# A change to a kernel

A Trainium2 kernel in raw Bass for eight cores. Each change is traced through the code before it is run; then its result is given, and at the end why.

## The inputs

From the reference program:

~~~python
D_MODEL = 1024
BATCH = 8
SEQ = 2048
DEPTH = 2
DEC_BATCH = 128
DEC_SEQ = 4
PAST_LEN = 16384
PAGE_SIZE = 128
EXPAND = 2
D_MIX = EXPAND * D_MODEL
D_A = D_MIX // 2
D_B = D_MIX - D_A
N_HEADS_A = 8
HEAD_DIM_A = D_A // N_HEADS_A
N_HEADS_B = 8
CONV_A_W = 31
CONV_B_W = 3
D_IN = 3 * D_A + 4 * D_B
RMS_EPS = 1e-6
LN_EPS = 1e-5
kernel_name = "hybrid_conformer_shortconv_decode_step"
def setup_inputs(seed: int = 0) -> dict:
    key = jax.random.key(seed)
    ks = jax.random.split(key, 14)
    f32 = jnp.float32
    x_prompt = jax.random.normal(ks[0], (BATCH, SEQ, D_MODEL), f32)
    x_sample = jax.random.normal(ks[1], (DEC_BATCH, DEC_SEQ, D_MODEL), f32)
    state_conv_a = 0.5 * jax.random.normal(ks[2], (DEPTH, DEC_BATCH, CONV_A_W - 1, D_A), f32)
    state_conv_b = 0.5 * jax.random.normal(ks[3], (DEPTH, DEC_BATCH, CONV_B_W - 1, D_B), f32)
    norm_g = 1.0 + 0.02 * jax.random.normal(ks[4], (DEPTH, D_MODEL), f32)
    w_in = jax.random.normal(ks[5], (DEPTH, D_MODEL, D_IN), f32) * D_MODEL ** -0.5
    conv_a_w = jax.random.normal(ks[6], (DEPTH, CONV_A_W, D_A), f32) * CONV_A_W ** -0.5
    conv_a_b = 0.01 * jax.random.normal(ks[7], (DEPTH, D_A), f32)
    ln_a_g = 1.0 + 0.02 * jax.random.normal(ks[8], (DEPTH, D_A), f32)
    ln_a_b = 0.01 * jax.random.normal(ks[9], (DEPTH, D_A), f32)
    conv_b_w = jax.random.normal(ks[10], (DEPTH, CONV_B_W, D_B), f32) * CONV_B_W ** -0.5
    w_out = jax.random.normal(ks[11], (DEPTH, D_MIX, D_MODEL), f32) * D_MIX ** -0.5
    final_g = 1.0 + 0.02 * jax.random.normal(ks[12], (D_MODEL,), f32)
    return {"x_prompt": x_prompt, "x_sample": x_sample,
            "state_conv_a": state_conv_a, "state_conv_b": state_conv_b,
            "norm_g": norm_g, "w_in": w_in, "conv_a_w": conv_a_w, "conv_a_b": conv_a_b,
            "ln_a_g": ln_a_g, "ln_a_b": ln_a_b, "conv_b_w": conv_b_w, "w_out": w_out,
            "final_g": final_g}
~~~

## The kernel

This version passes the check below. Parts that the changes do not touch are left out, as marked.

~~~python
from contextlib import ExitStack
import numpy as np
import concourse.bass as bass
import concourse.mybir as mybir
from concourse.bass_utils import run_bass_kernel_spmd
F32 = mybir.dt.float32
BF16 = mybir.dt.bfloat16
AF = mybir.ActivationFunctionType
ALU = mybir.AluOpType
N_CORES = 8
D = 1024
DEPTH = 2
SEQ = 2048
NS = 16
DS = 4
NSD = NS * DS
T = SEQ + NSD
KC = 8
WA = 31
WB = 3
RMS_EPS = 1e-6
LN_EPS = 1e-5
BLOCKS = [(0, 424), (424, 424), (848, 424), (1272, 424), (1696, 416)]
NB = len(BLOCKS)
BW = 424
NPL = SEQ - BLOCKS[-1][0]
# ... lines 27 to 39 stand in the diff
class Res:
    __slots__ = ("name", "w", "r")
    def __init__(self, name):
        self.name = name
        self.w = None
        self.r = []
class Op:
    __slots__ = ("eng", "fn", "deps", "idx", "sig", "cnt", "chan", "name")
class Prog:
    ENGS = ("pe", "act", "dve", "pool", "sp")
    def __init__(self):
        self.ops = {e: [] for e in self.ENGS}
        self.chan_ops = {}
    def op(self, eng, fn, reads=(), writes=(), chan=None, name="", relaxed=()):
        if not RELAX_INPLACE:
            relaxed = ()
        o = Op()
        o.eng, o.fn, o.chan, o.name = eng, fn, chan, name
        o.sig = False
        o.cnt = 0
        o.idx = len(self.ops[eng])
        deps = set()
        for r in reads:
            if r.w is not None and not (r in relaxed and r.w.eng == eng and r.w.chan is None):
                deps.add(r.w)
        for w in writes:
            rel = w in relaxed
            if w.w is not None and not (rel and w.w.eng == eng and w.w.chan is None):
                deps.add(w.w)
            for x in w.r:
                if not (rel and x.eng == eng and x.chan is None):
                    deps.add(x)
        deps.discard(o)
        keep = []
        for d in deps:
            if d.chan is None and chan is None and d.eng == eng:
                if eng == "pe":
                    continue
                if o.idx - d.idx > K_SAME:
                    continue
            keep.append(d)
            d.sig = True
        o.deps = keep
        for r in reads:
            r.r.append(o)
        for w in writes:
            w.w = o
            w.r = []
        self.ops[eng].append(o)
        if chan is not None:
            self.chan_ops.setdefault(chan, []).append(o)
        return o
    def emit(self, nc, block, sems, chan_sems, final_waits):
# ... lines 93 to 104 left out
        def run(eng_name):
            def body(e):
                waited = {}
                for o in self.ops[eng_name]:
                    need = {}
                    for d in o.deps:
                        s = chan_sems[d.chan] if d.chan is not None else sems[d.eng]
# ... lines 112 to 117 left out
                    ins = o.fn(e)
                    if o.chan is not None:
                        ins.then_inc(chan_sems[o.chan], 16)
                    elif o.sig:
                        ins.then_inc(sems[eng_name], 1)
                if eng_name == "sp":
                    for ch in final_waits:
                        e.wait_ge(chan_sems[ch], chan_total[ch])
            return body
        block.tensor(run("pe"))
        block.scalar(run("act"))
        block.vector(run("dve"))
        block.gpsimd(run("pool"))
        block.sync(run("sp"))
def build_nc():
    nc = bass.Bass("TRN2", target_bir_lowering=False)
    P = Prog()
    es = ExitStack()
    def din(name, shape, dt=F32):
        return nc.dram_tensor(name, list(shape), dt, kind="ExternalInput").ap()
    def dout(name, shape, dt=F32):
        return nc.dram_tensor(name, list(shape), dt, kind="ExternalOutput").ap()
    xT = din("xT", [128, KC, T])
    w_in_r = din("w_in_r", [DEPTH, 56, 128, 1024])
    w_out_r = din("w_out_r", [DEPTH, 16, 128, 1024])
# ... lines 143 to 149 stand in the diff
    y_fm = dout("y_fm", [128, KC, T])
    oa_p = dout("oa_p", [128, DEPTH, 8, WA - 1])
    ob_p = dout("ob_p", [128, DEPTH, 8, WB - 1])
    oa_copy = dout("oa_copy", [DEPTH, NS, WA - 1 - DS, D])
    oa_new = dout("oa_new", [128, DEPTH, 8, NSD])
    ob_new = dout("ob_new", [128, DEPTH, 8, NSD])
    def sb(name, shape, dt):
        return es.enter_context(nc.sbuf_tensor(name, list(shape), dt))
# ... lines 158 to 182 stand in the diff
    ones_v = sb("ones_v", [128, 128], BF16)
    ones_n = sb("ones_n", [128, 128], BF16)
    vecs = sb("vecs_sb", [128, 72], F32)
    cbias = sb("cbias", [128, 16], F32)
    cw_a = sb("cw_a_sb", [128, DEPTH, 8, 4 * NG], F32)
    cw_b = sb("cw_b_sb", [128, DEPTH, 8, WB], F32)
    psum = es.enter_context(nc.psum_tensor("ps", [128, 8, 512], F32))
    R = Res
    x_r = [[R(f"x{k}_{b}") for b in range(NB)] for k in range(KC)]
    h_r = [[R(f"h{k}_{b}") for b in range(NB)] for k in range(KC)]
    y_r = [[R(f"y{k}_{b}") for b in range(NB)] for k in range(4)]
# ... lines 194 to 203 stand in the diff
    d2_r = [R("d20"), R("d21")]
    cb_r = [R("cb0"), R("cb1")]
    th_r = [R(f"th{i}") for i in range(NTH)]
    sz_r = [R(f"sz{i}") for i in range(NSZ)]
    rstd_r = [R("rstd0"), R("rstd1")]
    tt_r = [R("tt0"), R("tt1")]
    acc_r = [R("acc0"), R("acc1")]
    oa_r = [R(f"oa{j}") for j in range(8)]
    ob_r = [R(f"ob{j}") for j in range(8)]
    hista_r, histb_r = R("hista"), R("histb")
    vecs_r, cmat_r, cwa_r, cwb_r = R("vecs"), R("cmat"), R("cwa"), R("cwb")
    ones_r = R("ones")
    cbias_r = R("cbias")
    bank_r = [R(f"bank{i}") for i in range(8)]
    class Rot:
        def __init__(self, ids):
            self.ids = list(ids)
            self.i = 0
        def next(self):
# ... lines 223 to 235 stand in the diff
        return name
    ch_c = [chan(f"const{i}") for i in range(5)]
    ch_x = [[chan(f"x{b}_{q}") for q in range(4)] for b in range(NB)]
# ... lines 239 to 245 stand in the diff
    ch_copy = chan("copy")
    def bank(i, n):
        return psum[:, i, 0:n]
    for b, (c0, n) in enumerate(BLOCKS):
        for q in range(4):
            P.op("sp", (lambda e, c0=c0, n=n, q=q: e.dma_start(out=x_sb[:, 2 * q:2 * q + 2, c0:c0 + n], in_=xT[:, 2 * q:2 * q + 2, c0:c0 + n])),
                 writes=[x_r[2 * q][b], x_r[2 * q + 1][b]], chan=ch_x[b][q])
    P.op("act", lambda e: e.dma_start(out=vecs[:], in_=vecs_d), writes=[vecs_r], chan=ch_c[0])
# ... lines 254 to 266 stand in the diff
            for j in range(4 * half, 4 * half + 4):
                for c in (8 + j, j, 16 + j):
                    wseq.append(w_in_r[l, c])
            for kk in range(4):
                wseq.append(w_out_r[l, 4 * half + kk])
        for half in range(2):
            for j in range(4 * half, 4 * half + 4):
                for c in (48 + j, 24 + j, 32 + j, 40 + j):
                    wseq.append(w_in_r[l, c])
            for kk in range(4):
                wseq.append(w_out_r[l, 8 + 4 * half + kk])
    wstate = {"loaded": 0, "next": 0}
    def w_prefetch(upto):
        while wstate["loaded"] < min(upto, len(wseq)):
# ... lines 281 to 287 stand in the diff
        wstate["next"] += k
        w_prefetch(start + NW)
        return [(start + i) % NW for i in range(k)]
    def mm_group(bk, n, pairs, reads):
        def fn(e):
            ins = None
            for i, (l_, r_) in enumerate(pairs):
# ... lines 295 to 307 stand in the diff
                out=sq[:, s, :, 0:n], in_=x_sb[:, 2 * kp:2 * kp + 2, c0:c0 + n], func=AF.Square)),
                reads=[x_r[2 * kp][b], x_r[2 * kp + 1][b]], writes=[sq_r[s]])
            def fn(e, s=s, kp=kp):
                ins = None
                for i in range(2):
                    ins = e.matmul(bank(bk, n), lhsT=ones_s[:], rhs=sq[:, s, i, 0:n],
# ... lines 314 to 333 stand in the diff
                    tile_ap, tres = th_t[:, oi, 0:n], th_r[oi]
                else:
# ... lines 336 to 348 stand in the diff
                pairs = [(wsl[:, slots[kk], m * 128:(m + 1) * 128], y_sb[:, kk, c0:c0 + n]) for kk in range(4)]
                mm_group(bk, n, pairs, reads=[w_r[s] for s in slots] + [y_r[kk][b] for kk in range(4)])
# ... lines 351 to 384 stand in the diff
                for q in range(4):
# ... lines 386 to 428 stand in the diff
        cbc = cbias[:, s["l"] * 8 + s["j"]:s["l"] * 8 + s["j"] + 1]
        P.op("dve", (lambda e: e.scalar_tensor_tensor(out=tt_t[:, it, 0:n], in0=bank(bd, n), scalar=cbc, in1=rstd_t[:, t, 0:n],
                                                      op0=ALU.add, op1=ALU.mult)),
             reads=[bank_r[bd], rstd_r[t], cbias_r], writes=[tt_r[it]])
    def st_silu(s):
        n, it, o = BLOCKS[s["b"]][1], s["tt"], s["l"] * 8 + s["j"]
        gcol, bcol = vecs[:, 32 + o:33 + o], vecs[:, 48 + o:49 + o]
        P.op("act", (lambda e: e.activation(out=tt_t[:, it, 0:n], in_=tt_t[:, it, 0:n], func=AF.Silu, scale=gcol, bias=bcol)),
             reads=[tt_r[it], vecs_r], writes=[tt_r[it]])
    def st_y(s):
        b, it, isz = s["b"], s["tt"], s["sz"]
        c0, n = BLOCKS[b]
# ... lines 441 to 490 stand in the diff
                op0=ALU.add, op1=ALU.mult)),
                reads=[bank_r[bv], th_r[ith]], writes=[oa_r[j]])
        rp = rot_rep.next()
        rn = npr + 4 * (NG - 1)
        for q in range(4):
            def fn(e, q=q):
                u = ubuf[32 * q:32 * q + 32, c0:c0 + rn]
                src = bass.AP(u.tensor, u.offset, [list(u.ap[0]), [1, 4], [1, rn]])
# ... lines 499 to 520 stand in the diff
        P.op("sp", (lambda e: e.dma_start(out=oa_new[:, l], in_=oa_t[:, :, WA - 1:])), reads=oa_r, chan=ch_oa)
    def b_hist(l, j):
        P.op("dve", (lambda e: e.tensor_copy(vbuf[:, VS:VS + (WB - 1) * NS], histb[:, l, j, :])),
             reads=[histb_r], writes=[vh_r])
    def b_step(l, j, b, slots):
        c0, n = BLOCKS[b]
        jj = j % 4
        last = b == NB - 1
        npr = NPL if last else n
        s_zb, s_gb, s_gc, s_hb = slots
        bzb = pool_all.next()
        proj(s_zb, b, bzb)
        if b == 0:
            b_hist(l, j)
        isz = rot_sz.next()
        P.op("act", (lambda e: e.activation(out=sz_t[:, isz, 0:n], in_=bank(bzb, n), func=AF.Silu)),
             reads=[bank_r[bzb]], writes=[sz_r[isz]])
        bgb = pool_all.next()
        proj(s_gb, b, bgb)
        P.op("dve", (lambda e: e.tensor_tensor(out=sz_t[:, isz, 0:n], in0=bank(bgb, n), in1=sz_t[:, isz, 0:n], op=ALU.mult)),
             reads=[bank_r[bgb], sz_r[isz]], writes=[sz_r[isz]])
        bgc = pool_all.next()
        proj(s_gc, b, bgc)
        igc = rot_th.next()
        P.op("act", (lambda e: e.activation(out=th_t[:, igc, 0:n], in_=bank(bgc, n), func=AF.Copy)),
             reads=[bank_r[bgc]], writes=[th_r[igc]])
        bhb = pool_all.next()
        proj(s_hb, b, bhb)
        P.op("dve", (lambda e: e.tensor_tensor(out=vbuf[:, VH + c0:VH + c0 + npr], in0=bank(bhb, npr), in1=th_t[:, igc, 0:npr], op=ALU.mult)),
             reads=[bank_r[bhb], th_r[igc]], writes=[v_r[b]])
        if last:
            P.op("dve", (lambda e: e.tensor_tensor(out=vbuf[:, VS + (WB - 1) * NS:VW], in0=psum[:, bhb, npr:n], in1=th_t[:, igc, npr:n], op=ALU.mult)),
                 reads=[bank_r[bhb], th_r[igc]], writes=[vs_r])
            P.op("dve", (lambda e: e.tensor_tensor(out=ob_t[:, j, :], in0=psum[:, bhb, npr - (WB - 1):n], in1=th_t[:, igc, npr - (WB - 1):n], op=ALU.mult)),
                 reads=[bank_r[bhb], th_r[igc]], writes=[ob_r[j]])
        parts = [(0, npr, lambda k: vbuf[:, c0 + k:c0 + k + npr], [v_r[b], (v_r[b - 1] if b else vpad_r)])]
        if last:
            parts.append((npr, n, lambda k: vbuf[:, VS + NS * k:VS + NS * k + NSD], [vs_r, vh_r]))
        iac = rot_acc.next()
        for a0, a1, vsl, creads in parts:
            for k in range(WB):
                wcol = cw_b[:, l, j, k:k + 1]
                if k == 0:
                    P.op("dve", (lambda e, a0=a0, a1=a1, vsl=vsl, wcol=wcol: e.tensor_scalar_mul(out=acc[:, iac, a0:a1], in0=vsl(0), scalar1=wcol)),
                         reads=creads + [cwb_r], writes=[acc_r[iac]])
                else:
                    P.op("dve", (lambda e, a0=a0, a1=a1, vsl=vsl, wcol=wcol, k=k: e.scalar_tensor_tensor(
                        out=acc[:, iac, a0:a1], in0=vsl(k), scalar=wcol, in1=acc[:, iac, a0:a1], op0=ALU.mult, op1=ALU.add)),
                        reads=creads + [cwb_r, acc_r[iac]], writes=[acc_r[iac]])
        P.op("dve", (lambda e: e.tensor_tensor(out=y_sb[:, jj, c0:c0 + n], in0=acc[:, iac, 0:n], in1=sz_t[:, isz, 0:n], op=ALU.mult)),
             reads=[acc_r[iac], sz_r[isz]], writes=[y_r[jj][b]])
    def b_finish(l):
# ... lines 573 to 625 stand in the diff
        sem_ctx[e] = es.enter_context(nc.semaphore(f"s_{e}"))
    chan_sems = {c: es.enter_context(nc.semaphore(f"c_{c}")) for c in chans}
    block = es.enter_context(nc.Block())
    P.emit(nc, block, sem_ctx, chan_sems, final_waits)
    es.close()
    return nc
_NC_CACHE = {}
def _get_nc():
    if "nc" not in _NC_CACHE:
        _NC_CACHE["nc"] = build_nc()
    return _NC_CACHE["nc"]
def _prep_shared(norm_g, w_in, conv_a_w, conv_a_b, ln_a_g, ln_a_b, conv_b_w, w_out, final_g):
    f = np.float32
    w_in_r = np.ascontiguousarray(
        np.asarray(w_in, f).reshape(DEPTH, KC, 128, 56, 128).transpose(0, 3, 2, 1, 4)).reshape(DEPTH, 56, 128, 1024)
    w_out_r = np.ascontiguousarray(np.asarray(w_out, f).reshape(DEPTH, 16, 128, 1024))
    wpad = np.concatenate([np.zeros((DEPTH, 1, D), f), np.asarray(conv_a_w, f)], axis=1)
    cw_a = np.ascontiguousarray(
        wpad.reshape(DEPTH, NG, 4, 8, 4, 32).transpose(5, 2, 0, 3, 1, 4)).reshape(128, DEPTH, 8, 4 * NG)
    cw_b = np.ascontiguousarray(np.asarray(conv_b_w, f).reshape(DEPTH, WB, 8, 128).transpose(3, 0, 2, 1))
    def pv(v):
        return np.asarray(v, f).reshape(-1, 8, 128).transpose(2, 0, 1).reshape(128, -1)
    vecs = np.ascontiguousarray(np.concatenate(
        [pv(norm_g), pv(conv_a_b), pv(ln_a_g), pv(ln_a_b), pv(np.asarray(final_g, f)[None])], axis=1))
    cmat = np.zeros((128, 160), f)
    cmat[:, 0:128] = np.eye(128, dtype=f) - f(1.0 / 128)
    cmat[:, 128:160] = 0.5 * np.repeat(np.eye(32, dtype=f), 4, axis=0)
    return dict(w_in_r=w_in_r, w_out_r=w_out_r, cw_a=cw_a, cw_b=cw_b, vecs=vecs, cmat=cmat)
def kernel(x_prompt, x_sample, state_conv_a, state_conv_b, norm_g, w_in, conv_a_w, conv_a_b,
           ln_a_g, ln_a_b, conv_b_w, w_out, final_g):
    f = np.float32
    nc = _get_nc()
    shared = _prep_shared(norm_g, w_in, conv_a_w, conv_a_b, ln_a_g, ln_a_b, conv_b_w, w_out, final_g)
    x_prompt = np.asarray(x_prompt, f)
    x_sample = np.asarray(x_sample, f)
    state_conv_a = np.asarray(state_conv_a, f)
    state_conv_b = np.asarray(state_conv_b, f)
    in_maps = []
    for c in range(N_CORES):
        xs = x_sample[NS * c:NS * (c + 1)].transpose(1, 0, 2).reshape(NS * DS, D)
        xt = np.concatenate([x_prompt[c], xs], axis=0)
# ... lines 667 to 673 stand in the diff
        in_maps.append(m)
    res = run_bass_kernel_spmd(nc, in_maps, core_ids=list(range(N_CORES)))
    y_prompt = np.empty((N_CORES, SEQ, D), f)
    y_sample = np.empty((N_CORES * NS, DS, D), f)
    na_p = np.empty((DEPTH, N_CORES, WA - 1, D), f)
    nb_p = np.empty((DEPTH, N_CORES, WB - 1, D), f)
    na_s = np.empty((DEPTH, N_CORES * NS, WA - 1, D), f)
    nb_s = np.empty((DEPTH, N_CORES * NS, WB - 1, D), f)
    for c in range(N_CORES):
        r = res.results[c]
        yfm = np.asarray(r["y_fm"], f)
        ytm = yfm.transpose(2, 1, 0).reshape(T, D)
        y_prompt[c] = ytm[:SEQ]
        y_sample[NS * c:NS * (c + 1)] = ytm[SEQ:].reshape(DS, NS, D).transpose(1, 0, 2)
        oap = np.asarray(r["oa_p"], f)
        na_p[:, c] = oap.transpose(1, 3, 2, 0).reshape(DEPTH, WA - 1, D)
        obp = np.asarray(r["ob_p"], f)
        nb_p[:, c] = obp.transpose(1, 3, 2, 0).reshape(DEPTH, WB - 1, D)
        na_s[:, NS * c:NS * (c + 1), :WA - 1 - DS] = np.asarray(r["oa_copy"], f)
        oan = np.asarray(r["oa_new"], f).reshape(128, DEPTH, 8, DS, NS)
        na_s[:, NS * c:NS * (c + 1), WA - 1 - DS:] = oan.transpose(1, 4, 3, 2, 0).reshape(DEPTH, NS, DS, D)
# ... lines 695 to 697 left out
~~~

## The check

Each version is built for the chip and then run in the instruction-level simulator with its race detector on. The run must end, and the outputs must be finite and agree with the reference within bounds. A version can fail by a data race, a semaphore race, a deadlock, NaN or inf, wrong values, a read of memory that it has not written, or a refusal by the build. The simulator fills memory that was never written with NaN and refuses most reads of bytes that still belong to an earlier tile. The race detector takes semaphore waits and drains, with what follows from them, as order. Queue order serves between TensorE's matmuls and transposes, except in the row-tile case below; on another engine it does not order a compute instruction's write after an earlier compute instruction's read, whatever the distance. It also counts as data races, when nothing orders them, two engines on one PSUM bank and 32-partition quadrant, reads included; two matmuls from different row tiles of one tiling mode into one bank and quadrant; and two Pool instructions in which different Q7 cores both read or both write the same 16 partitions, the cores being counted from each operand's start partition. A wait on an engine's compute instruction covers its earlier compute instructions. Most reads of SBUF or PSUM bytes last written under another tensor's name are refused, padding included.

## Change 1, to the kernel above

~~~diff
--- before.py
+++ after.py
@@ -27,13 +27,12 @@
 NW = 9
 UP = 31
 UHN = (WA - 1) * NS
-USW = NS * (WA + DS)
+USW = NS * (WA - 1 + DS)
 NG = 8
 RW = BW + 4 * (NG - 1)
-RSW = NSD * NG
-NR = 3
-VH = 2
-VS = VH + SEQ
+NR = 4
+VH = UP
+VS = UP + SEQ
 VW = VS + NS * (WB - 1 + DS)
 K_SAME = 3
 RELAX_INPLACE = False
@@ -143,7 +142,7 @@
     cw_a_d = din("cw_a", [128, DEPTH, 8, 4 * NG])
     cw_b_d = din("cw_b", [128, DEPTH, 8, WB])
     vecs_d = din("vecs", [128, 72])
-    hist_a_d = din("hist_a", [128, DEPTH, 8, UHN])
+    hist_a_d = din("hist_a", [128, DEPTH, 8, UHN + WA])
     hist_b_d = din("hist_b", [128, DEPTH, 8, (WB - 1) * NS])
     sa_orig = din("sa_orig", [DEPTH, NS, WA - 1, D])
     cmat_d = din("cmat", [128, 160])
@@ -158,25 +157,29 @@
     x_sb = sb("x_sb", [128, KC, T], F32)
     h_sb = sb("h_sb", [128, KC, T], BF16)
     y_sb = sb("y_sb", [128, 4, T], BF16)
-    ubuf = sb("ubuf", [128, UP + SEQ], BF16)
+    ubuf = sb("ubuf", [128, VW], BF16)
+    vbuf = ubuf
     usam = sb("usam", [128, USW], BF16)
     rep = sb("rep", [128, NR, 4, RW], BF16)
-    reps = sb("reps", [128, 4, RSW], BF16)
-    vbuf = sb("vbuf", [128, VW], BF16)
     wsl = sb("wsl", [128, NW, 1024], BF16)
     wc = sb("wc", [128, 2, 4 * NG, 32], BF16)
     sq = sb("sq", [128, 2, 2, BW], BF16)
     d2 = sb("d2", [128, 2, BW], BF16)
     cb = sb("cb", [128, 2, BW], BF16)
-    NTH, NSZ = 2, 5
+    NTH, NSZ, NRR = 2, 6, 2
     th_t = sb("th_t", [128, NTH, BW], F32)
     sz_t = sb("sz_t", [128, NSZ, BW], F32)
     rstd_t = sb("rstd_t", [128, 2, BW], F32)
     tt_t = sb("tt_t", [128, 2, BW], F32)
-    acc = sb("acc", [128, 2, BW], F32)
+    acc_f = sb("acc", [128, 32 * WA], F32)
+    acc = acc_f[:, 0:2 * BW].rearrange("p (a n) -> p a n", a=2)
+    prod = acc_f[:, 0:32 * WA].rearrange("p (n k) -> p n k", k=WA)
+    cbs = sb("cbs", [128, NSD], BF16)
+    rr_t = sb("rr_t", [128, NRR, BW], F32)
+    cmat16 = sb("cmat16", [128, 128], BF16)
     oa_t = sb("oa_t", [128, 8, WA - 1 + NSD], F32)
     ob_t = sb("ob_t", [128, 8, WB - 1 + NSD], F32)
-    hista = sb("hista", [128, UHN], F32)
+    hista = sb("hista", [128, UHN + WA], F32)
     histb = sb("histb", [128, DEPTH, 8, (WB - 1) * NS], F32)
     cmat = sb("cmat_sb", [128, 160], F32)
     ones_s = sb("ones_s", [128, 128], BF16)
@@ -194,10 +197,11 @@
     u_r = [R(f"u{b}") for b in range(NB)]
     us_r, uh_r = R("usam"), R("uhist")
     rep_r = [R(f"rep{i}") for i in range(NR)]
-    reps_r = R("reps")
-    v_r = [R(f"v{b}") for b in range(NB)]
+    v_r = u_r
+    cbs_r, cm16_r = R("cbs"), R("cm16")
+    rr_r = [R(f"rr{i}") for i in range(NRR)]
     vs_r, vh_r = R("vsam"), R("vhist")
-    pad_r, vpad_r = R("pad"), R("vpad")
+    pad_r = vpad_r = R("pad")
     w_r = [R(f"w{i}") for i in range(NW)]
     wc_r = [R("wc0"), R("wc1")]
     sq_r = [R("sq0"), R("sq1")]
@@ -223,13 +227,11 @@
             v = self.ids[self.i % len(self.ids)]
             self.i += 1
             return v
-    pool_a = Rot([0, 1, 2])
-    pool_c = Rot([5, 6, 7])
+    pool_o = Rot(range(4))
     pool_all = Rot(range(8))
-    VARB = 3
     rot_th, rot_sz, rot_sq = Rot(range(NTH)), Rot(range(NSZ)), Rot(range(2))
     rot_d2, rot_cb, rot_acc, rot_rep = Rot(range(2)), Rot(range(2)), Rot(range(2)), Rot(range(NR))
-    rot_rs, rot_tt = Rot(range(2)), Rot(range(2))
+    rot_rr, rot_tt = Rot(range(NRR)), Rot(range(2))
     chans = []
     def chan(name):
         chans.append(name)
@@ -239,7 +241,6 @@
     ch_w = [chan(f"w{i}") for i in range(NW)]
     ch_hista = chan("hista")
     ch_rep = [chan(f"rep{i}") for i in range(NR)]
-    ch_reps = chan("reps")
     ch_out = [chan(f"out{i}") for i in range(NTH + NSZ)]
     ch_oa = chan("oa")
     ch_ob = chan("ob")
@@ -254,13 +255,10 @@
     P.op("act", lambda e: e.dma_start(out=cmat[:], in_=cmat_d), writes=[cmat_r], chan=ch_c[1])
     P.op("act", lambda e: e.dma_start(out=cw_a[:], in_=cw_a_d), writes=[cwa_r], chan=ch_c[2])
     P.op("act", lambda e: e.dma_start(out=cw_b[:], in_=cw_b_d), writes=[cwb_r], chan=ch_c[3])
-    P.op("act", lambda e: e.dma_start(out=histb[:], in_=hist_b_d), writes=[histb_r], chan=ch_c[4])
     P.op("dve", lambda e: e.memset(ones_s[:], 1.0 / D), writes=[ones_r])
     P.op("dve", lambda e: e.memset(ones_v[:], 1.0 / 128), writes=[ones_r])
     P.op("dve", lambda e: e.memset(ones_n[:], -1.0 / 128), writes=[ones_r])
     P.op("dve", lambda e: e.memset(ubuf[:, 0:UP], 0.0), writes=[pad_r])
-    P.op("dve", lambda e: e.memset(usam[:, 0:NS], 0.0), writes=[pad_r])
-    P.op("dve", lambda e: e.memset(vbuf[:, 0:VH], 0.0), writes=[vpad_r])
     wseq = []
     for l in range(DEPTH):
         for half in range(2):
@@ -281,7 +279,7 @@
             i = wstate["loaded"]
             s = i % NW
             P.op("pool", (lambda e, i=i, s=s: e.dma_start(out=wsl[:, s, :], in_=wseq[i])),
-                 writes=[w_r[s]], chan=ch_w[s], name=f"wload{i}")
+                 reads=([x_r[7][3 if i < 6 else 4]] if 3 <= i < NW else []), writes=[w_r[s]], chan=ch_w[s], name=f"wload{i}")
             wstate["loaded"] += 1
     def w_get_batch(k):
         start = wstate["next"]
@@ -295,13 +293,18 @@
                 ins = e.matmul(bank(bk, n), lhsT=l_, rhs=r_, start=(i == 0), stop=(i == len(pairs) - 1))
             return ins
         P.op("pe", fn, reads=reads, writes=[bank_r[bk]])
-    def proj(slot, b, bk):
+    def proj(slot, b, bk, by_k=False):
         c0, n = BLOCKS[b]
+        if by_k:
+            for k in range(KC):
+                P.op("pe", (lambda e, k=k: e.matmul(bank(bk, n), lhsT=wsl[:, slot, k * 128:(k + 1) * 128], rhs=h_sb[:, k, c0:c0 + n],
+                                                    start=(k == 0), stop=(k == KC - 1))),
+                     reads=[w_r[slot], h_r[k][b]], writes=[bank_r[bk]])
+            return
         mm_group(bk, n, [(wsl[:, slot, k * 128:(k + 1) * 128], h_sb[:, k, c0:c0 + n]) for k in range(KC)],
                  reads=[w_r[slot]] + [h_r[k][b] for k in range(KC)])
-    def rms_stats(b, pl):
+    def rms_stats(b, bk):
         c0, n = BLOCKS[b]
-        bk = pl.next()
         for kp in range(4):
             s = rot_sq.next()
             P.op("act", (lambda e, s=s, kp=kp: e.activation(
@@ -314,20 +317,20 @@
                                    start=(kp == 0 and i == 0), stop=(kp == 3 and i == 1))
                 return ins
             P.op("pe", fn, reads=[sq_r[s], ones_r], writes=[bank_r[bk]])
-        rs = rot_rs.next()
-        P.op("act", (lambda e: e.activation(out=rstd_t[:, rs, 0:n], in_=bank(bk, n), func=AF.Ln, bias=RMS_EPS)),
-             reads=[bank_r[bk]], writes=[rstd_r[rs]])
-        P.op("act", (lambda e: e.activation(out=rstd_t[:, rs, 0:n], in_=rstd_t[:, rs, 0:n], func=AF.Exp, scale=-0.5)),
-             reads=[rstd_r[rs]], writes=[rstd_r[rs]])
+        rs = rot_rr.next()
+        P.op("act", (lambda e: e.activation(out=rr_t[:, rs, 0:n], in_=bank(bk, n), func=AF.Ln, bias=RMS_EPS)),
+             reads=[bank_r[bk]], writes=[rr_r[rs]])
+        P.op("act", (lambda e: e.activation(out=rr_t[:, rs, 0:n], in_=rr_t[:, rs, 0:n], func=AF.Exp, scale=-0.5)),
+             reads=[rr_r[rs]], writes=[rr_r[rs]])
         return rs
-    def rms_apply(gcol0, b, rs, final=False):
+    def rms_apply(gcol0, b, rs, final=False, ks=range(KC)):
         c0, n = BLOCKS[b]
-        for k in range(KC):
+        for k in ks:
             if not final:
                 P.op("dve", (lambda e, k=k: e.scalar_tensor_tensor(
                     out=h_sb[:, k, c0:c0 + n], in0=x_sb[:, k, c0:c0 + n], scalar=vecs[:, gcol0 + k:gcol0 + k + 1],
-                    in1=rstd_t[:, rs, 0:n], op0=ALU.mult, op1=ALU.mult)),
-                    reads=[x_r[k][b], rstd_r[rs], vecs_r], writes=[h_r[k][b]])
+                    in1=rr_t[:, rs, 0:n], op0=ALU.mult, op1=ALU.mult)),
+                    reads=[x_r[k][b], rr_r[rs], vecs_r], writes=[h_r[k][b]])
             else:
                 oi = (b * KC + k) % (NTH + NSZ)
                 if oi < NTH:
@@ -336,13 +339,12 @@
                     tile_ap, tres = sz_t[:, oi - NTH, 0:n], sz_r[oi - NTH]
                 P.op("dve", (lambda e, k=k, tile_ap=tile_ap: e.scalar_tensor_tensor(
                     out=tile_ap, in0=x_sb[:, k, c0:c0 + n], scalar=vecs[:, gcol0 + k:gcol0 + k + 1],
-                    in1=rstd_t[:, rs, 0:n], op0=ALU.mult, op1=ALU.mult)),
-                    reads=[x_r[k][b], rstd_r[rs], vecs_r], writes=[tres])
+                    in1=rr_t[:, rs, 0:n], op0=ALU.mult, op1=ALU.mult)),
+                    reads=[x_r[k][b], rr_r[rs], vecs_r], writes=[tres])
                 P.op("sp", (lambda e, k=k, tile_ap=tile_ap: e.dma_start(out=y_fm[:, k, c0:c0 + n], in_=tile_ap)),
                      reads=[tres], chan=ch_out[oi])
-    def out_round(pl, hook=None, after=None):
+    def out_round(pl, hook=None):
         slots = w_get_batch(4)
-        rs_of = {}
         for b, (c0, n) in enumerate(BLOCKS):
             for m in range(KC):
                 bk = pl.next()
@@ -351,34 +353,35 @@
                 P.op("dve", (lambda e, bk=bk, m=m, c0=c0, n=n: e.tensor_tensor(
                     out=x_sb[:, m, c0:c0 + n], in0=x_sb[:, m, c0:c0 + n], in1=bank(bk, n), op=ALU.add)),
                     reads=[bank_r[bk], x_r[m][b]], writes=[x_r[m][b]])
-                if hook is not None and m % 2 == 1:
-                    hook()
-                if after is not None and m == 3 and b >= 2:
-                    after[1](b - 2, rs_of[b - 2])
-            if after is not None and b >= 1:
-                rs_of[b - 1] = after[0](b - 1)
-        if after is not None:
-            after[1](NB - 2, rs_of[NB - 2])
-            rs_of[NB - 1] = after[0](NB - 1)
-            after[1](NB - 1, rs_of[NB - 1])
+                if hook is not None:
+                    hook(b, m)
     def a_head_prep(l, j):
         s = j % 2
         P.op("dve", (lambda e: e.tensor_tensor(
             out=wc[:, s, :, :], in0=cmat[:, 128:160].unsqueeze(1).broadcast_to([128, 4 * NG, 32]),
             in1=cw_a[:, l, j, :].unsqueeze(2).broadcast_to([128, 4 * NG, 32]), op=ALU.mult)),
             reads=[cmat_r, cwa_r], writes=[wc_r[s]])
+    def a_hist_load(l, j):
+        P.op("sp", (lambda e: e.dma_start(out=hista[:], in_=hist_a_d[:, l, j])), writes=[hista_r], chan=ch_hista)
     def a_hist(l, j):
-        P.op("sp", (lambda e: e.dma_start(out=hista[:], in_=hist_a_d[:, l, j])), writes=[hista_r], chan=ch_hista)
-        P.op("dve", (lambda e: e.tensor_scalar_mul(out=usam[:, NS:NS + UHN], in0=hista[:], scalar1=2.0)),
+        P.op("dve", (lambda e: e.tensor_scalar_mul(out=usam[:, 0:UHN], in0=hista[:, 0:UHN], scalar1=2.0)),
              reads=[hista_r], writes=[uh_r])
-    q_conv, q_mean, q_var, q_tt, q_silu, q_y = [], [], [], [], [], []
+    def a_samp(hf):
+        t0 = 32 * hf
+        def win(e):
+            u = usam[:, t0:t0 + 32]
+            return bass.AP(u.tensor, u.offset, [list(u.ap[0]), [1, 32], [NS, WA]])
+        P.op("dve", (lambda e: e.scalar_tensor_tensor(
+            out=prod[:, :, :], in0=win(e), scalar=0.5, in1=hista[:, UHN:UHN + WA].unsqueeze(1).broadcast_to([128, 32, WA]),
+            op0=ALU.mult, op1=ALU.mult)),
+            reads=[us_r, uh_r, hista_r], writes=acc_r)
+        P.op("dve", (lambda e: e.tensor_reduce(out=cbs[:, t0:t0 + 32], in_=prod[:, :, :], axis=mybir.AxisListType.X, op=ALU.add)),
+             reads=acc_r, writes=[cbs_r])
     def st_conv(s):
         l, j, b = s["l"], s["j"], s["b"]
-        c0, n = BLOCKS[b]
-        last = b == NB - 1
-        npr = NPL if last else n
+        npr = NPL if b == NB - 1 else BLOCKS[b][1]
         ms, rp = j % 2, s["rep"]
-        s["bd"] = bd = pool_c.next()
+        bd = s["bd"]
         def fn(e):
             ins = None
             for m in range(NG):
@@ -386,43 +389,39 @@
                     w = wc[:, ms, 4 * m + q, :]
                     ins = e.matmul(psum[32 * q:32 * q + 32, bd, 0:npr], lhsT=w, rhs=rep[:, rp, q, 4 * m:4 * m + npr],
                                    start=(m == 0), stop=False, tile_position=(0, 32 * q), skip_group_check=True)
-                if last:
-                    for q in range(4):
-                        w = wc[:, ms, 4 * m + q, :]
-                        ins = e.matmul(psum[32 * q:32 * q + 32, bd, npr:n], lhsT=w, rhs=reps[:, q, NSD * m:NSD * m + NSD],
-                                       start=False, stop=False, tile_position=(0, 32 * q), skip_group_check=True)
             return ins
-        P.op("pe", fn, reads=[wc_r[ms], rep_r[rp]] + ([reps_r] if last else []), writes=[bank_r[bd]])
+        P.op("pe", fn, reads=[wc_r[ms], rep_r[rp]], writes=[bank_r[bd]])
         s["cb"] = ic = rot_cb.next()
-        P.op("dve", (lambda e: e.tensor_copy(cb[:, ic, 0:n], bank(bd, n))), reads=[bank_r[bd]], writes=[cb_r[ic]])
+        P.op("dve", (lambda e: e.tensor_copy(cb[:, ic, 0:npr], bank(bd, npr))), reads=[bank_r[bd]], writes=[cb_r[ic]])
     def st_mean(s):
         n, bd, ic = BLOCKS[s["b"]][1], s["bd"], s["cb"]
-        P.op("pe", (lambda e: e.matmul(bank(bd, n), lhsT=ones_n[:], rhs=cb[:, ic, 0:n], start=False, stop=True, skip_group_check=True)),
-             reads=[cb_r[ic], ones_r], writes=[bank_r[bd]])
+        last = s["b"] == NB - 1
+        npr = NPL if last else n
+        def fn(e):
+            ins = e.matmul(bank(bd, npr), lhsT=ones_n[:], rhs=cb[:, ic, 0:npr], start=False, stop=True, skip_group_check=True)
+            if last:
+                ins = e.matmul(psum[:, bd, npr:n], lhsT=cmat16[:], rhs=cbs[:], start=False, stop=True, skip_group_check=True)
+            return ins
+        P.op("pe", fn, reads=[cb_r[ic], ones_r] + ([cbs_r, cm16_r] if last else []), writes=[bank_r[bd]])
         s["d2"] = i2 = rot_d2.next()
         cbc = cbias[:, s["l"] * 8 + s["j"]:s["l"] * 8 + s["j"] + 1]
         P.op("act", (lambda e: e.activation(out=d2[:, i2, 0:n], in_=bank(bd, n), func=AF.Square, bias=cbc)),
              reads=[bank_r[bd], cbias_r], writes=[d2_r[i2]])
-    def st_var(pair):
+    def st_var(pair, vb):
         nn = [BLOCKS[s["b"]][1] for s in pair]
         for t, s in enumerate(pair):
-            n = nn[t]
-            mm_group(VARB + t, n, [(ones_v[:], d2[:, s["d2"], 0:n])], reads=[d2_r[s["d2"]], ones_r])
+            mm_group(vb + t, nn[t], [(ones_v[:], d2[:, s["d2"], 0:nn[t]])], reads=[d2_r[s["d2"]], ones_r])
+            s["rs"] = t
         n = min(nn)
-        if len(pair) == 2 and nn[0] == nn[1]:
-            P.op("act", (lambda e: e.activation(out=rstd_t[:, :, 0:n], in_=psum[:, VARB:VARB + 2, 0:n], func=AF.Ln, bias=LN_EPS)),
-                 reads=[bank_r[VARB], bank_r[VARB + 1]], writes=rstd_r)
-            P.op("act", (lambda e: e.activation(out=rstd_t[:, :, 0:n], in_=rstd_t[:, :, 0:n], func=AF.Exp, scale=-0.5)),
-                 reads=rstd_r, writes=rstd_r)
-        else:
-            for t, s in enumerate(pair):
-                P.op("act", (lambda e, t=t, n=nn[t]: e.activation(out=rstd_t[:, t, 0:n], in_=bank(VARB + t, n), func=AF.Ln, bias=LN_EPS)),
-                     reads=[bank_r[VARB + t]], writes=[rstd_r[t]])
-            for t, s in enumerate(pair):
-                P.op("act", (lambda e, t=t, n=nn[t]: e.activation(out=rstd_t[:, t, 0:n], in_=rstd_t[:, t, 0:n], func=AF.Exp, scale=-0.5)),
-                     reads=[rstd_r[t]], writes=[rstd_r[t]])
-        for t, s in enumerate(pair):
-            s["rs"] = t
+        P.op("act", (lambda e: e.activation(out=rstd_t[:, :, 0:n], in_=psum[:, vb:vb + 2, 0:n], func=AF.Ln, bias=LN_EPS)),
+             reads=[bank_r[vb], bank_r[vb + 1]], writes=rstd_r)
+        for t in range(2):
+            if nn[t] > n:
+                P.op("act", (lambda e, t=t: e.activation(out=rstd_t[:, t, n:nn[t]], in_=psum[:, vb + t, n:nn[t]], func=AF.Ln, bias=LN_EPS)),
+                     reads=[bank_r[vb + t]], writes=[rstd_r[t]])
+        n = max(nn)
+        P.op("act", (lambda e: e.activation(out=rstd_t[:, :, 0:n], in_=rstd_t[:, :, 0:n], func=AF.Exp, scale=-0.5)),
+             reads=rstd_r, writes=rstd_r)
     def st_tt(s):
         n, bd, t = BLOCKS[s["b"]][1], s["bd"], s["rs"]
         s["tt"] = it = rot_tt.next()
@@ -441,50 +440,36 @@
         jj = s["j"] % 4
         P.op("dve", (lambda e: e.tensor_tensor(out=y_sb[:, jj, c0:c0 + n], in0=tt_t[:, it, 0:n], in1=sz_t[:, isz, 0:n], op=ALU.mult)),
              reads=[tt_r[it], sz_r[isz]], writes=[y_r[jj][b]])
-    def hook_g():
-        if len(q_var) >= 2:
-            pair = [q_var.pop(0), q_var.pop(0)]
-            st_var(pair)
-            q_tt.extend(pair)
-    def hook_v():
-        while q_y:
-            st_y(q_y.pop(0))
-        if q_conv:
-            s = q_conv.pop(0)
-            st_conv(s)
-            q_mean.append(s)
-        while q_tt:
-            s = q_tt.pop(0)
-            st_tt(s)
-            q_silu.append(s)
-    def hook_z():
-        if q_mean:
-            s = q_mean.pop(0)
-            st_mean(s)
-            q_var.append(s)
-        while q_silu:
-            s = q_silu.pop(0)
-            st_silu(s)
-            q_y.append(s)
-    def a_step(l, j, b, slots):
+    q_conv, q_var, q_tt, q_silu, q_y, q_samp = [], [], [], [], [], []
+    def a_step(st, by_k, pre_v):
+        l, j, b, g = st["l"], st["j"], st["b"], st["g"]
         c0, n = BLOCKS[b]
-        sg, sv, szw = slots
+        sg, sv, szw = st["slots"]
+        odd = g % 2
         last = b == NB - 1
         npr = NPL if last else n
-        bg = pool_a.next()
-        proj(sg, b, bg)
+        bg, bv, bz = (1, 2, 3) if odd else (0, 1, 0)
+        proj(sg, b, bg, by_k)
         ith = rot_th.next()
         P.op("act", (lambda e: e.activation(out=th_t[:, ith, 0:n], in_=bank(bg, n), func=AF.Tanh, scale=0.5)),
              reads=[bank_r[bg]], writes=[th_r[ith]])
-        hook_g()
-        bv = pool_a.next()
+        if odd:
+            pair = q_conv[0:2] if len(q_conv) >= 2 else []
+            del q_conv[0:len(pair)]
+            for s in pair:
+                st_conv(s)
+        elif q_var:
+            st_var(q_var, 2)
+            q_tt.extend(q_var)
+            q_var.clear()
+        pre_v()
         proj(sv, b, bv)
         P.op("dve", (lambda e: e.scalar_tensor_tensor(
             out=ubuf[:, UP + c0:UP + c0 + npr], in0=th_t[:, ith, 0:npr], scalar=1.0, in1=bank(bv, npr), op0=ALU.add, op1=ALU.mult)),
             reads=[bank_r[bv], th_r[ith]], writes=[u_r[b]])
         if last:
             P.op("dve", (lambda e: e.scalar_tensor_tensor(
-                out=usam[:, NS + UHN:USW], in0=th_t[:, ith, npr:n], scalar=1.0, in1=psum[:, bv, npr:n], op0=ALU.add, op1=ALU.mult)),
+                out=usam[:, UHN:USW], in0=th_t[:, ith, npr:n], scalar=1.0, in1=psum[:, bv, npr:n], op0=ALU.add, op1=ALU.mult)),
                 reads=[bank_r[bv], th_r[ith]], writes=[us_r])
             P.op("dve", (lambda e: e.scalar_tensor_tensor(
                 out=oa_t[:, j, :], in0=th_t[:, ith, npr - (WA - 1):n], scalar=1.0, in1=psum[:, bv, npr - (WA - 1):n],
@@ -499,22 +484,55 @@
                 return e.dma_start(out=rep[:, rp, q, 0:rn], in_=src)
             P.op("sp", fn, reads=[u_r[b], (u_r[b - 1] if b else pad_r)], writes=[rep_r[rp]] if q == 0 else [], chan=ch_rep[rp])
         rep_r[rp].w = P.ops["sp"][-1]
-        if last:
-            for q in range(4):
-                def fns(e, q=q):
-                    u = usam[32 * q:32 * q + 32, 0:RSW]
-                    src = bass.AP(u.tensor, u.offset, [list(u.ap[0]), [NS, 4], [1, RSW]])
-                    return e.dma_start(out=reps[:, q, :], in_=src)
-                P.op("sp", fns, reads=[us_r, uh_r, pad_r], writes=[reps_r] if q == 0 else [], chan=ch_reps)
-            reps_r.w = P.ops["sp"][-1]
-        hook_v()
-        bz = pool_a.next()
+        if odd:
+            for s in pair:
+                st_mean(s)
+                q_var.append(s)
+        while q_tt:
+            s = q_tt.pop(0)
+            st_tt(s)
+            q_silu.append(s)
         proj(szw, b, bz)
         isz = rot_sz.next()
         P.op("act", (lambda e: e.activation(out=sz_t[:, isz, 0:n], in_=bank(bz, n), func=AF.Silu)),
              reads=[bank_r[bz]], writes=[sz_r[isz]])
-        hook_z()
-        q_conv.append({"l": l, "j": j, "b": b, "rep": rp, "sz": isz})
+        while q_silu:
+            s = q_silu.pop(0)
+            st_silu(s)
+            st_y(s)
+        st["rep"], st["sz"], st["bd"] = rp, isz, 4 + g % 4
+        q_conv.append(st)
+        if last:
+            a_samp(0)
+            q_samp.append(1)
+        elif q_samp:
+            a_samp(q_samp.pop())
+    def drain_hook(b, m):
+        at = b * KC + m
+        if at == 0 and q_samp:
+            a_samp(q_samp.pop())
+        if at in (1, 13):
+            st_var(q_var, 2)
+            pool_o.i = 0
+            q_tt.extend(q_var)
+            q_var.clear()
+        elif at == 5:
+            for s in q_conv:
+                st_conv(s)
+        elif at == 9:
+            for s in q_conv:
+                st_mean(s)
+                q_var.append(s)
+            q_conv.clear()
+        elif at in (4, 18):
+            while q_tt:
+                s = q_tt.pop(0)
+                st_tt(s)
+                st_silu(s)
+                q_y.append(s)
+        elif at in (6, 20):
+            while q_y:
+                st_y(q_y.pop(0))
     def a_finish(l):
         P.op("dve", (lambda e: e.tensor_scalar_mul(out=oa_t[:], in0=oa_t[:], scalar1=0.5)), reads=oa_r, writes=oa_r)
         P.op("sp", (lambda e: e.dma_start(out=oa_p[:, l], in_=oa_t[:, :, 0:WA - 1])), reads=oa_r, chan=ch_oa)
@@ -573,53 +591,71 @@
         P.op("sp", (lambda e: e.dma_start(out=ob_p[:, l], in_=ob_t[:, :, 0:WB - 1])), reads=ob_r, chan=ch_ob)
         P.op("sp", (lambda e: e.dma_start(out=ob_new[:, l], in_=ob_t[:, :, WB - 1:])), reads=ob_r, chan=ch_ob)
     w_prefetch(NW)
+    P.op("dve", (lambda e: e.tensor_copy(cmat16[:], cmat[:, 0:128])), reads=[cmat_r], writes=[cm16_r])
     P.op("pe", (lambda e: e.matmul(psum[:, 7, 0:16], lhsT=cmat[:, 0:128], rhs=vecs[:, 16:32], start=True, stop=True)),
          reads=[cmat_r, vecs_r], writes=[bank_r[7]])
     P.op("act", (lambda e: e.activation(out=cbias[:], in_=psum[:, 7, 0:16], func=AF.Copy)),
          reads=[bank_r[7]], writes=[cbias_r])
     a_head_prep(0, 0)
-    rot_drain = [hook_v, hook_z, hook_g]
+    rs_of = {}
     for l in range(DEPTH):
         if l == 0:
-            for b in range(NB):
-                rs = rms_stats(b, pool_a)
-                rms_apply(0, b, rs)
+            rs_of[0] = rms_stats(0, 4)
+            rms_apply(0, 0, rs_of[0])
+            rs_of[1] = rms_stats(1, 5)
         for half in range(2):
             for j in range(4 * half, 4 * half + 4):
                 slots = w_get_batch(3)
-                a_hist(l, j)
                 for b in range(NB):
-                    a_step(l, j, b, slots)
-                    if b == 1 and j + 1 < 8:
-                        a_head_prep(l, j + 1)
-            st = {"i": 0}
-            def drain():
-                if st["i"] > 0:
-                    rot_drain[(st["i"] - 1) % 3]()
-                st["i"] += 1
-            out_round(pool_a, hook=drain)
-            for _ in range(2):
-                for f in rot_drain:
-                    f()
+                    st = {"l": l, "j": j, "b": b, "g": (j % 4) * NB + b, "slots": slots}
+                    def pre_v():
+                        if j == 0 and b + 1 < NB:
+                            rms_apply(l * 8, b + 1, rs_of[b + 1])
+                            if b + 2 < NB and b + 2 not in rs_of:
+                                rs_of[b + 2] = rms_stats(b + 2, 6 + b % 2)
+                    a_step(st, j == 0, pre_v)
+                    if b == 1:
+                        a_hist_load(l, j)
+                    if b == 3:
+                        a_hist(l, j)
+                        if j + 1 < 8:
+                            a_head_prep(l, j + 1)
+            pool_o.i = 0
+            out_round(pool_o, hook=drain_hook)
         a_finish(l)
+        rs_of.clear()
+        if l == 0:
+            P.op("act", lambda e: e.dma_start(out=histb[:], in_=hist_b_d), writes=[histb_r], chan=ch_c[4])
         for half in range(2):
             for j in range(4 * half, 4 * half + 4):
                 slots = w_get_batch(4)
                 for b in range(NB):
                     b_step(l, j, b, slots)
-            nxt = None
-            if half == 1:
-                if l + 1 < DEPTH:
-                    a_head_prep(l + 1, 0)
-                    nxt = ((lambda b: rms_stats(b, pool_all)), (lambda b, rs, l=l: rms_apply((l + 1) * 8, b, rs)))
-                else:
-                    nxt = ((lambda b: rms_stats(b, pool_all)), (lambda b, rs: rms_apply(64, b, rs, final=True)))
-            out_round(pool_all, after=nxt)
-        for l2 in [l]:
-            b_finish(l2)
+            hook = None
+            if half == 1 and l + 1 < DEPTH:
+                a_head_prep(l + 1, 0)
+                def hook(b, m):
+                    if b == 1 and m == 3:
+                        rs_of[0] = rms_stats(0, pool_all.next())
+                    elif b == 2 and m == 3:
+                        rs_of[1] = rms_stats(1, pool_all.next())
+                    elif b == 3:
+                        rms_apply((l + 1) * 8, 0, rs_of[0], ks=[m])
+                    elif b == 4 and m == 3:
+                        rs_of[2] = rms_stats(2, pool_all.next())
+            elif half == 1:
+                def hook(b, m):
+                    if m == 1 and b >= 1:
+                        rs_of[b - 1] = rms_stats(b - 1, pool_all.next())
+                    elif m == 5 and b >= 1:
+                        rms_apply(64, b - 1, rs_of[b - 1], final=True)
+            out_round(pool_all, hook=hook)
+        b_finish(l)
         if l == 0:
             for l2 in range(DEPTH):
                 P.op("act", (lambda e, l2=l2: e.dma_start(out=oa_copy[l2], in_=sa_orig[l2, :, DS:WA - 1, :])), chan=ch_copy)
+    rs_of[NB - 1] = rms_stats(NB - 1, pool_all.next())
+    rms_apply(64, NB - 1, rs_of[NB - 1], final=True)
     final_waits = ch_out + [ch_oa, ch_ob, ch_copy]
     sem_ctx = {}
     for e in Prog.ENGS:
@@ -667,7 +703,9 @@
         xT = np.ascontiguousarray(xt.reshape(T, KC, 128).transpose(2, 1, 0))
         sa = state_conv_a[:, NS * c:NS * (c + 1)]
         sbb = state_conv_b[:, NS * c:NS * (c + 1)]
-        hist_a = np.ascontiguousarray(sa.reshape(DEPTH, NS, WA - 1, 8, 128).transpose(4, 0, 3, 2, 1)).reshape(128, DEPTH, 8, (WA - 1) * NS)
+        hist_a = np.concatenate([
+            sa.reshape(DEPTH, NS, WA - 1, 8, 128).transpose(4, 0, 3, 2, 1).reshape(128, DEPTH, 8, (WA - 1) * NS),
+            np.asarray(conv_a_w, f).reshape(DEPTH, WA, 8, 128).transpose(3, 0, 2, 1)], axis=3)
         hist_b = np.ascontiguousarray(sbb.reshape(DEPTH, NS, WB - 1, 8, 128).transpose(4, 0, 3, 2, 1)).reshape(128, DEPTH, 8, (WB - 1) * NS)
         m = dict(shared)
         m.update(xT=xT, hist_a=hist_a, hist_b=hist_b, sa_orig=np.ascontiguousarray(sa))
~~~

### Trace

1. The diff, hunk by hunk.
- Constants: `USW` 544, `NR = 4`, `VH = UP` (31), `VS = UP + SEQ` (2079), `VW` 2175; `RSW` goes.
- `hist_a_d` grows by `WA` columns.
- Buffers: `vbuf = ubuf`; `reps` goes; `rep` has four slots, `sz_t` six; `acc_f` with views `acc` and `prod`; new `cbs`, `rr_t`, `cmat16`.
- Trackers: `v_r = u_r`, one pad tracker, new `cbs_r`, `cm16_r`, `rr_r`.
- Rotations: `pool_o` on banks 0 to 3, `rot_rr`; `ch_reps` goes.
- Setup: the `histb` load moves; memsets of `usam` and `vbuf` go.
- Weight loads 3 to 8 read an `x_r` tracker.
- `proj` gains `by_k`; rms takes a bank and uses `rr_t`; `out_round` calls `hook(b, m)`.
- Samples of branch A go to `a_samp` on the Vector engine; `st_conv` covers the prompt only.
- `st_mean`, `st_var`, `a_step` and `drain_hook` are rescheduled, conv banks `4 + g % 4`.
- Main loop: lazy rms, new hooks; the host appends conv weights to `hist_a`.

2. SBUF space. Bytes per partition: x 67584, h 33792, y 16896, ubuf 4350, usam 1088, rep 14464, wsl 18432, wc 4096, sq 3392, d2 1696, cb 1696, th 3392, sz 10176, rstd 3392, tt 3392, acc 3968, cbs 128, rr 3392, cmat16 256, oa 3008, ob 2112, hista 2044, histb 2048, cmat 640, three ones 768, vecs 288, cbias 64, cw_a 2048, cw_b 192. The sum is 208794. The Trainium skill's SBUF page gives about 208 KiB usable. The margin of about 4,000 bytes absorbs small alignment padding.

3. Sample conv. `usam` holds 30 history rows of 16 and 4 new rows. The window is `[1, 32], [NS, WA]` from `t0`; the largest index is 32 + 31 + 480 = 543, inside 544. History columns 0:480 come from `a_hist` at b = 3, columns 480:544 from the last block's write, both before `a_samp(0)`. History is doubled and new rows are (tanh + 1) * v, hence `scalar=0.5` is right. `prod` is 32 * 31 = 992 floats, exactly `acc_f`; it is written before the reduce under `acc_r`. The reduce writes bf16 `cbs`; how the builder treats that output is not in the printed lines.

4. Is `hista` replaced while the second half of `a_samp` still needs it? The first half runs at b = 4, the second in the next head's b = 0 step; the load is issued after b = 1. The last head of a half pops at drain position 0. The `hista_r` reader list makes the DMA wait. Closed.

5. Are both `cbs` halves ready at `st_mean`? For g = 4 the conv and mean come at g = 7; the second half was written at 5. For g = 9 the mean is at 11, the half at 10. For g = 19 the mean is at drain 9, the half at 0. The next overwrite follows each mean in program order. Closed.

6. PSUM bits in columns 352:416. `st_conv` has `start=(m == 0)` on each of four quadrants, which clears the whole bank in that quadrant, and then writes only 0:352. The `cmat16` matmul with `start=False` finds clear bits and overwrites, as the PSUM page of the Trainium skill describes. The centring matrix I - 1/128 is symmetric. The mean matmul for 0:352 accumulates on set bits. Closed.

7. Pipeline by hand. g = 1 has one queued entry, so no conv. g = 3 takes (0,1), banks 4 and 5; `st_var` runs at 4, with tt, silu and y in that step. g = 5 takes (2,3), banks 6 and 7; g = 19 takes (16,17) and leaves (18,19). Rep slot 0 is rewritten at g = 4, after its conv at 3; sz slot 0 at g = 6, after `st_y` at 4. Drain: var at 1, tt at 4, y at 6, before output block 1 starts at position 8; (18,19) have y at 20, before block 3 at 24. Closed.

8. Can ACT and DVE read one bank unordered, since readers get no mutual edge? On a conv bank, Square (ACT) precedes `st_tt` (DVE), and `st_tt` needs `rstd_r`, which needs the variance matmul, which needs d2 from Square. The chain orders them. The cb copy is before the PE mean write, which waits for it. Closed.

9. Does `st_var` read unset rstd columns? Pair (4,5) has widths 416 and 424; Exp covers 0:424 of both. Columns 416:424 of slot 0 hold an earlier finite result from pairs (0,1) and (2,3), and `st_tt` reads only 416 of it. Closed.

10. rms slots. Layer 0: stats 0 and 1 take rr slots 0 and 1; block 0 is applied; then apply 1 and stats 2 (slot 0, bank 6), apply 2 and stats 3 (slot 1, bank 7), apply 3 and stats 4. In layer 1, stats 2 comes at b = 4 after block 0 was applied during b = 3. Each slot is consumed before reuse. All edges point to earlier ops, so no cycle can form; the `x_r[7]` read on weight loads waits on input DMAs that wait on nothing.

11. Shared `ubuf`/`vbuf`. V is now written by the unchanged line `out=vbuf[:, VH + c0:VH + c0 + npr]`, i.e. time t at column 31 + t. The taps come from the unchanged line in `parts`, `lambda k: vbuf[:, c0 + k:c0 + k + npr]`. Do these agree? With `VH = 2`, column t + k held time t + k - 2: a causal three-tap window. With `VH = 31`, column t + k holds time t + k - 31. For b = 0, t = 0, k = 2 reads column 2, a pad zero, where the current value in column 31 is needed. For b = 1, t = 424, k = 2 reads column 426, time 395 in place of 424. For the last block, t = 2047, k = 2 reads column 2049, time 2018. Every prompt position gets taps 29 steps too old. No diff hunk touches `parts`.

12. Does that read fail earlier as unwritten or racing memory? Columns for block b span c0 to c0 + npr + 1, at most 2049. They are pad zeros, block b - 1 or block b, all written, and the reads name `v_r[b]` and `v_r[b - 1]` or the pad. The acc chain has self-waits that also cover older DVE reads before later writes. Rep DMAs are readers of `u_r`, so v writes wait for them. The values are finite and ordered.

13. Sample taps of branch B use `VS + NS * k`, and both writes use `VS`, so they stay right. `ob_p` comes straight from PSUM. The damage is in the prompt: y = acc * sz feeds `w_out`, then `x_sb`, in both layers. Random v at a wrong lag is uncorrelated with the reference, so the error is of the order of the branch itself. The later layer's prompt state outputs also change.

14. Weighing: scheduling, banks, rotations and space close. The offset mismatch of step 11 is certain on every schedule and gives finite values. The one open point is the bf16 output of the add reduce, which the printed lines do not settle. The forecast is wrong values in the prompt output.

Verdict before the run: it gives wrong values (chance of passing: 3 in 100).

### Result

The version was refused by the build.

~~~text
AssertionError: Activation input 0 (ps) has a count below 1 in its access pattern [[4096, 128], [1, 0]] ([step, count] per dimension): it is an empty slice. Skip the instruction when the slice is empty (on trn2 a count of 0 can hang the engine's next instruction)
  line 665, in build_nc: P.emit(nc, block, sem_ctx, chan_sems, final_waits)
  line 127, in emit: block.scalar(run("act"))
  line 117, in body: ins = o.fn(e)
  line 420, in <lambda>: P.op("act", (lambda e, t=t: e.activation(out=rstd_t[:, t, n:nn[t]], in_=psum[:, vb + t, n:nn[t]], func=AF.Ln, bias=LN_EPS)),
~~~

## Trying a fix

The message reports Activation input `ps` with count 0, from the leftover Ln in `st_var`. Its lambdas run in `emit`, after `n = max(nn)` has replaced `n = min(nn)`. For widths 416 and 424 the slice `n:nn[t]` becomes 424:424; the first Ln likewise reads 0:424 of both banks. The added `n = max(nn)` sets this off; both Ln lambdas must bind the minimum. Two printed faults stand behind it. Step 11's tap offset needs `VH - (WB - 1)`. At g = 5 and 15 the second `a_samp` overwrites `prod` four Vector instructions after the first half's reduce: two `cb` copies and one `ubuf` write lie between. `o.idx - d.idx > K_SAME` drops that wait, and those three wait on nothing later than the reduce; `K_SAME = 4` keeps it.

~~~diff
--- before.py
+++ after.py
@@ -35,5 +35,5 @@
 VS = UP + SEQ
 VW = VS + NS * (WB - 1 + DS)
-K_SAME = 3
+K_SAME = 4
 RELAX_INPLACE = False
 class Res:
@@ -414,9 +414,9 @@
             s["rs"] = t
         n = min(nn)
-        P.op("act", (lambda e: e.activation(out=rstd_t[:, :, 0:n], in_=psum[:, vb:vb + 2, 0:n], func=AF.Ln, bias=LN_EPS)),
+        P.op("act", (lambda e, n=n: e.activation(out=rstd_t[:, :, 0:n], in_=psum[:, vb:vb + 2, 0:n], func=AF.Ln, bias=LN_EPS)),
              reads=[bank_r[vb], bank_r[vb + 1]], writes=rstd_r)
         for t in range(2):
             if nn[t] > n:
-                P.op("act", (lambda e, t=t: e.activation(out=rstd_t[:, t, n:nn[t]], in_=psum[:, vb + t, n:nn[t]], func=AF.Ln, bias=LN_EPS)),
+                P.op("act", (lambda e, t=t, n=n: e.activation(out=rstd_t[:, t, n:nn[t]], in_=psum[:, vb + t, n:nn[t]], func=AF.Ln, bias=LN_EPS)),
                      reads=[bank_r[vb + t]], writes=[rstd_r[t]])
         n = max(nn)
@@ -572,5 +572,5 @@
             P.op("dve", (lambda e: e.tensor_tensor(out=ob_t[:, j, :], in0=psum[:, bhb, npr - (WB - 1):n], in1=th_t[:, igc, npr - (WB - 1):n], op=ALU.mult)),
                  reads=[bank_r[bhb], th_r[igc]], writes=[ob_r[j]])
-        parts = [(0, npr, lambda k: vbuf[:, c0 + k:c0 + k + npr], [v_r[b], (v_r[b - 1] if b else vpad_r)])]
+        parts = [(0, npr, lambda k: vbuf[:, VH - (WB - 1) + c0 + k:VH - (WB - 1) + c0 + k + npr], [v_r[b], (v_r[b - 1] if b else vpad_r)])]
         if last:
             parts.append((npr, n, lambda k: vbuf[:, VS + NS * k:VS + NS * k + NSD], [vs_r, vh_r]))
~~~

The bound minimum makes the leftover slice 416:424 and keeps the pair read inside written columns; Exp still covers 0:424, finite from earlier pairs. The taps now read columns 29 + c0 + k, so the last tap meets the current time. The extra waits are on earlier instructions of the same engine and cannot form a cycle. The build stopped before the Vector engine was emitted, so the bf16 output of the add reduce is the main open risk. Chance of passing: 66 in 100.

The patched version was refused by the build.

~~~text
ValueError: Not accumulating in float32! This might be a precision bug. Fix or silence `with nc.allow_low_precision(reason=...):`
  line 665, in build_nc: P.emit(nc, block, sem_ctx, chan_sems, final_waits)
  line 128, in emit: block.vector(run("dve"))
  line 117, in body: ins = o.fn(e)
  line 378, in <lambda>: P.op("dve", (lambda e: e.tensor_reduce(out=cbs[:, t0:t0 + 32], in_=prod[:, :, :], axis=mybir.AxisListType.X, op=ALU.add)),
~~~

### A second try, on top of the first

The Activation message is gone, so the first fault is cured; the build now reaches the Vector engine and shows a fault that the first one hid, the point step 3 left open. The message refuses the add reduce in `a_samp` because it does not accumulate in float32: `prod` is F32, but the output `cbs[:, t0:t0 + 32]` is BF16. The change set this off by declaring `cbs` as BF16 and reducing straight into it. `st_mean` still needs BF16 there beside `cmat16`. This repair gives the sum an F32 output and rounds afterwards, without silencing the refusal. A new `cbs_f` takes the reduce, and a tracked `tensor_copy` rounds it into `cbs`. Making `cbs` itself F32 would instead put a float32 operand beside a BF16 one in the matmul.

~~~diff
--- before.py
+++ after.py
@@ -176,4 +176,5 @@
     prod = acc_f[:, 0:32 * WA].rearrange("p (n k) -> p n k", k=WA)
     cbs = sb("cbs", [128, NSD], BF16)
+    cbs_f = sb("cbs_f", [128, NSD], F32)
     rr_t = sb("rr_t", [128, NRR, BW], F32)
     cmat16 = sb("cmat16", [128, 128], BF16)
@@ -200,4 +201,5 @@
     v_r = u_r
     cbs_r, cm16_r = R("cbs"), R("cm16")
+    cbsf_r = R("cbsf")
     rr_r = [R(f"rr{i}") for i in range(NRR)]
     vs_r, vh_r = R("vsam"), R("vhist")
@@ -376,6 +378,8 @@
             op0=ALU.mult, op1=ALU.mult)),
             reads=[us_r, uh_r, hista_r], writes=acc_r)
-        P.op("dve", (lambda e: e.tensor_reduce(out=cbs[:, t0:t0 + 32], in_=prod[:, :, :], axis=mybir.AxisListType.X, op=ALU.add)),
-             reads=acc_r, writes=[cbs_r])
+        P.op("dve", (lambda e: e.tensor_reduce(out=cbs_f[:, t0:t0 + 32], in_=prod[:, :, :], axis=mybir.AxisListType.X, op=ALU.add)),
+             reads=acc_r, writes=[cbsf_r])
+        P.op("dve", (lambda e: e.tensor_copy(cbs[:, t0:t0 + 32], cbs_f[:, t0:t0 + 32])),
+             reads=[cbsf_r], writes=[cbs_r])
     def st_conv(s):
         l, j, b = s["l"], s["j"], s["b"]
~~~

The reduce now writes F32, and the copy waits for it, being the next Vector instruction. That wait also orders every later write of `prod` after the reduce, so one more instruction between the halves does no harm. `st_mean` follows the copy through `cbs_r`. The new buffer takes 256 of the about 4,000 spare bytes. What remains is a race or a value error that no run has yet reached. Chance of passing: 77 in 100.

The patched version passed the check.

The run confirms that the F32 sum with a rounding copy clears the last refusal and that the patched version passes; it was not run on a chip. The patch cures both refusals and gives up no part of the change. "must bind the minimum" is too strong: a separate name for the maximum would do. No run tested the tap offset or `K_SAME = 4` alone; the copy's wait also orders `prod`, so the larger constant may add waits that are not needed.

## Why change 1 failed

Python closures look a variable up when they are called, the printed `emit` calls them at `ins = o.fn(e)` after `st_var` has returned, and the builder refuses an empty slice, which the first message states. Before the change the remainders did not exist: `st_var` set `n` to the minimum and did not rebind it, and the lambdas of its unequal branch bound `n=nn[t]`.

The second refusal has its own rule, stated by its message: an add `tensor_reduce` that does not accumulate in float32 is refused unless it is silenced with `nc.allow_low_precision`. The kernel before the change had no such reduce; its sample convolution accumulated in the F32 `psum`.

On a chip. The build refuses this version, so no program exists and nothing reaches a chip.

The trace in hindsight. Step 9 went wrong. That "Exp covers 0:424 of both" is true, but the step assumed that the earlier Ln operations kept the minimum, and never asked when each lambda reads `n`. The remainder lambda binds only `t=t`, and `n = max(nn)` stands below it in the same function. Its account of columns 416:424 as leftovers of earlier pairs was also false for this version: with the late value the first Ln itself would write them.

Step 14's statement that scheduling, banks, rotations and space close rested partly on that step, and its forecast of wrong values came from a later stage than the refusals.

Step 3 left the bf16 output of the reduce open, and step 14 named it as the one open point; the first try's run showed that the builder refuses it.

The mismatch in step 11 is real by the code: `VH` moved to 31 while the taps still started at `c0 + k`. The patched version does not have it. Its effect on the outputs was not run alone, and neither was the order of the two `a_samp` halves over `prod`, on which the trace was silent.

To carry over. When a change adds deferred lambdas over a variable that the same function rebinds afterwards, or adds such a rebinding below existing ones, evaluate each slice with the variable's final value, taking a case in which an immediate `if` test used the earlier one.
